# A change to a kernel

A Trainium2 kernel in Tile for eight cores. Each change is traced through the code before it is run; then its result is given, and at the end why.

## The inputs

From the reference program:

~~~python
D_MODEL = 1024
BATCH = 1
SEQ = 256
DEPTH = 2
CHUNK = 64
N_MIXERS = 2
N_HEADS = 16
HEAD_DIM = D_MODEL // N_HEADS
IDX_HEADS = 8
IDX_DIM = 64
TOPK_MAX = 256
Q_BLOCK = 128
ATTN_SPLITS = (D_MODEL, 2 * D_MODEL, 3 * D_MODEL,
               3 * D_MODEL + IDX_HEADS * IDX_DIM,
               3 * D_MODEL + IDX_HEADS * IDX_DIM + IDX_DIM)
ATTN_PROJ = 3 * D_MODEL + IDX_HEADS * IDX_DIM + IDX_DIM + IDX_HEADS
SSM_WIDTH = D_MODEL
SSM_GROUP = 16
SSM_GROUPS = SSM_WIDTH // SSM_GROUP
SSM_STATE = 64
SSM_GROUP_BLOCK = 16
D_FF = 2816
CONV_WIDTH = 3
EPS = 1e-6
kernel_name = 'hybrid_dsa_s5_convffn_adaln'
_drawn_inputs = setup_float32
def setup_float32(seed: int = 0) -> dict:
    key = jax.random.key(0)
    ks = jax.random.split(key, 24)
    f32 = jnp.float32
    n_attn = (DEPTH + 1) // 2
    n_ssm = DEPTH // 2
    G, P, GS = SSM_GROUPS, SSM_STATE, SSM_GROUP
    def nrm(k, shape, std):
        return std * jax.random.normal(k, shape, f32)
    lam_im_base = math.pi * jnp.arange(P, dtype=f32)
    return {
        'x': nrm(ks[0], (BATCH, SEQ, D_MODEL), 1.0),
        'c': nrm(ks[1], (BATCH, D_MODEL), 1.0),
        'mod_w': nrm(ks[2], (DEPTH, D_MODEL, 6 * D_MODEL), 0.5 * D_MODEL ** -0.5),
        'mod_b': nrm(ks[3], (DEPTH, 6 * D_MODEL), 0.02),
        'norm_mix_g': 1.0 + nrm(ks[4], (DEPTH, D_MODEL), 0.02),
        'norm_ffn_g': 1.0 + nrm(ks[5], (DEPTH, D_MODEL), 0.02),
        'attn_w_in': nrm(ks[6], (n_attn, D_MODEL, ATTN_PROJ), D_MODEL ** -0.5),
        'attn_w_out': nrm(ks[7], (n_attn, D_MODEL, D_MODEL), D_MODEL ** -0.5),
        'ssm_w_in': nrm(ks[8], (n_ssm, D_MODEL, SSM_WIDTH), D_MODEL ** -0.5),
        'ssm_lam_re': -0.5 + nrm(ks[9], (n_ssm, G, P), 0.01),
        'ssm_lam_im': lam_im_base + nrm(ks[10], (n_ssm, G, P), 0.01),
        'ssm_log_dt': jax.random.uniform(ks[11], (n_ssm, G), f32,
                                         minval=math.log(1e-3), maxval=math.log(1e-1)),
        'ssm_b_re': nrm(ks[12], (n_ssm, G, P, GS), (2.0 * GS) ** -0.5),
        'ssm_b_im': nrm(ks[13], (n_ssm, G, P, GS), (2.0 * GS) ** -0.5),
        'ssm_c_re': nrm(ks[14], (n_ssm, G, GS, P), 0.5),
        'ssm_c_im': nrm(ks[15], (n_ssm, G, GS, P), 0.5),
        'ssm_d': nrm(ks[16], (n_ssm, G, GS), 1.0),
        'ssm_w_glu': nrm(ks[17], (n_ssm, SSM_WIDTH, 2 * D_MODEL), SSM_WIDTH ** -0.5),
        'ffn_w_up': nrm(ks[18], (DEPTH, D_MODEL, 2 * D_FF), D_MODEL ** -0.5),
        'ffn_conv_w': nrm(ks[19], (DEPTH, CONV_WIDTH, 2 * D_FF), CONV_WIDTH ** -0.5),
        'ffn_conv_b': nrm(ks[20], (DEPTH, 2 * D_FF), 0.02),
        'ffn_w_down': nrm(ks[21], (DEPTH, D_FF, D_MODEL), D_FF ** -0.5),
        'final_g': 1.0 + nrm(ks[22], (D_MODEL,), 0.02),
    }
def setup_float32(seed=0):
    import zlib
    import numpy as np
    out = dict(_drawn_inputs(seed))
    spreads = {}
    factors = {'norm_mix_g': 2.717,
     'norm_ffn_g': 6.643,
     'ssm_lam_re': 200.0,
     'ffn_conv_b': 7.192,
     'final_g': 24.568,
     'ssm_lam_im': 64.0,
     'ssm_log_dt': 64.0,
     'ssm_b_re': 64.0,
     'ssm_b_im': 64.0,
     'ssm_c_re': 64.0,
     'ssm_c_im': 64.0}
    for name, (base, spread) in spreads.items():
        noise = np.random.default_rng([zlib.crc32(name.encode()), seed]).standard_normal(out[name].shape)
        drawn = base * np.exp(spread * noise) if base else spread * noise
        out[name] = __import__('jax').numpy.asarray(drawn.astype(out[name].dtype))
    for name, factor in factors.items():
        out[name] = (out[name] * factor).astype(out[name].dtype)
    return out
def setup_inputs():
    return {k: jnp.asarray(v).astype(jnp.bfloat16) for k, v in setup_float32(0).items()}
~~~

## The kernel

This version passes the check below. Parts that the changes do not touch are left out, as marked.

~~~python
import numpy as np
import ml_dtypes
from concourse import mybir, bass
BF = mybir.dt.bfloat16
F16 = mybir.dt.float16
F32 = mybir.dt.float32
ACT = mybir.ActivationFunctionType
ALU = mybir.AluOpType
AX = mybir.AxisListType
G8 = [list(range(8))]
ALLAX = ("core_a", "core_b", "hbm")
NEG = -1.0e30
EPS = 1e-6
LCH = 4
NCH = 64
# ... lines 16 to 31 left out
def _ap(t, off, dims):
    b = t[:]
    return bass.AP(b.tensor, b.offset + off, [list(b.ap[0])] + [list(d) for d in dims])
def kernel(tc, ins, outs):
    nc = tc.nc
    out = outs[0]
    V, S, T, P = nc.vector, nc.scalar, nc.tensor, nc.gpsimd
# ... lines 39 to 66 left out
    NF = f32c.shape[1]
# ... lines 68 to 73 left out
    c_f32 = nc.inline_tensor(f32c, name="c_f32")
# ... lines 75 to 77 left out
    es = ExitStack()
    with es:
# ... lines 80 to 86 stand in the diff
        def bank(dt=F32, pool=None):
# ... lines 88 to 93 stand in the diff
            tc.add_manual_dep(a.ins, b.ins.name, SYNC)
        paced = []
        def load(out, in_, pace=True):
            d = nc.sync.dma_start(out=out, in_=in_)
            if pace:
                if len(paced) >= 2:
                    after(d, paced[-2])
                paced.append(d)
            return d
        def exchange(*moves):
            with tc.collective(replica_groups=G8, shared_outs=[m[1] for m in moves], sems=len(moves)) as cc:
                incs = []
                for (kind, o, i, pat), sem in zip(moves, cc.sems):
                    incs.append(cc.remote_dma_broadcast_einops(o, i, remote_sem=sem, **{kind: pat}))
                for (kind, o, i, pat), sem, inc in zip(moves, cc.sems, incs):
                    cc.wait_inc(sem, inc, acquire=[o])
        AG = "R p f -> S p R f"
        A2A = "R P S F -> S P R F"
        jobs = []
        def pump(n):
            while n and jobs:
                try:
                    next(jobs[0])
                    n -= 1
                except StopIteration:
                    jobs.pop(0)
        def drain(j):
            if j in jobs:
# ... lines 122 to 127 stand in the diff
        xo = sb([32, 1024], BF, "xo", "t2d")
        nc.scalar.dma_start(out=xo[:], in_=ins["x"][0])
        for i in range(2):
            nc.sync.dma_start(out=mw[0][:, 1024 * i:1024 * i + 1024], in_=ins["mod_w"][0][:, 1024 * i:1024 * i + 1024])
        bfk = sb([128, 256], BF, "bfk")
        nc.scalar.dma_start(out=bfk[:], in_=c_bf[:, :])
# ... lines 134 to 152 stand in the diff
            load(wqkv[:, i], awin[:, :, bass.ds(pid * 128 + 1024 * i, 128)])
        admt = sb([32, 256], F32, "admt")
# ... lines 155 to 159 left out
        bre = ins["ssm_b_re"][0].rearrange("g p c -> p g c")
        bim = ins["ssm_b_im"][0].rearrange("g p c -> p g c")
        nc.sync.dma_start(out=bA[0:64], in_=bre)
# ... lines 163 to 168 stand in the diff
        gmask = f32k[:, 32:40]
        jrow = f32k[:, 40:40 + NCH]
        selT = f32k[0:32, 40 + NCH:168 + NCH]
        hmask = f32k[:, 168 + NCH:184 + NCH].rearrange("p (a h) -> p a h", a=2)
        pmask = f32k[:, 184 + NCH:186 + NCH]
        epst = sb([128, 1], F32, "epst")
        V.memset(epst[:], EPS)
        onesf = sb([128, 128], F32, "onesf")
        V.memset(onesf[:], 1.0 / 1024)
        onesb_ = sb([128, 128], BF, "onesb")
        V.memset(onesb_[:], 1.0 / 1024)
        onesb = onesb_[:]
        Oz = sb([128, 2, 8, LCH, 32], BF, "Oz")
# ... lines 182 to 184 left out
        cwT = sb([128, 3, 16], F32, "cwT")
# ... lines 186 to 199 left out
        rowsT = sb([128, 136], F32, "rowsT")
# ... lines 201 to 204 left out
        def mod_part(l, t0, t1, sp, pool=None):
            n = t1 - t0
            pm = bank(pool=pool)
            pv = pm[:, 0:2 * n].rearrange("p (t two) -> p t two", two=2)
            for t in range(n):
                T.matmul(pv[:, t, :], mw[l][:, (t0 + t) * 128:(t0 + t + 1) * 128], c2[:], start=True, stop=True)
            V.tensor_reduce(sp[:], pv, axis=AX.X, op=ALU.add)
# ... lines 212 to 215 left out
        xT = sb([128, 8, 32], F32, "xT")
# ... lines 217 to 223 left out
        exchange(("repeat", ev0[:], sp0[:], AG))
        def bct(a, n=8):
            return a.unsqueeze(2).to_broadcast([128, n, 32])
        def bck(a, n=8):
            return a.unsqueeze(1).to_broadcast([128, n, 32])
        def rstd_of(x, tag, precise=False):
# ... lines 230 to 254 stand in the diff
        NP_ = LCH + 1
        MAGIC = 12582912.0
        I2PI = float(np.float32(1.0 / (2 * np.pi)))
        TWOPI = 6.2831845
# ... lines 259 to 261 left out
        th = sb([128, 8], F32, "th")
        mag = sb([128, 8, NP_], F32, "mag")
# ... lines 264 to 274 stand in the diff
        def frac(dst, src, n):
            V.tensor_scalar(n, src, MAGIC, MAGIC, op0=ALU.add, op1=ALU.subtract)
            V.tensor_tensor(dst, src, n, op=ALU.subtract)
        def trig():
            lt = bank(BF, pp)
            T.transpose(lt[:, 0:8], lrow[:].rearrange("g a p -> g (a p)")[:, 0:128], idb[0:8, 0:8])
            T.transpose(lt[:, 8:16], lrow[:].rearrange("g a p -> g (a p)")[:, 128:256], idb[0:8, 0:8])
# ... lines 282 to 300 left out
            V.scalar_tensor_tensor(th[:], nn[:], -c2_, th[:], op0=ALU.mult, op1=ALU.add)
            yield
            V.scalar_tensor_tensor(th[:], nn[:], -float(np.float32(2 * np.pi - 6.28125 - np.float64(c2_))), th[:], op0=ALU.mult, op1=ALU.add)
            yield
            V.tensor_scalar(phi[:], th[:], I2PI, None, op0=ALU.mult)
            yield
            V.tensor_scalar(th[:], phi[:], float(LCH), None, op0=ALU.mult)
# ... lines 308 to 330 stand in the diff
            V.tensor_tensor(d1[:], lam[:, 0, :], lam[:, 0, :], op=ALU.mult)
            V.tensor_tensor(d2[:], lam[:, 1, :], lam[:, 1, :], op=ALU.mult)
            yield
            V.tensor_tensor(d1[:], d1[:], d2[:], op=ALU.add)
# ... lines 335 to 352 left out
            V.tensor_tensor(t1[:], t1[:], t2[:], op=ALU.add)
# ... lines 354 to 356 left out
            V.tensor_tensor(t3[:], t3[:], t4[:], op=ALU.subtract)
            yield
# ... lines 359 to 365 stand in the diff
            yield
            V.tensor_tensor(u1[:], bB[:], b16(cf[:, 1, :]), op=ALU.mult)
            yield
            V.tensor_tensor(bb[:, 1], bB[:], b16(cf[:, 0, :]), op=ALU.mult)
            yield
            V.tensor_tensor(u2[:], bA[:], b16(cf[:, 1, :]), op=ALU.mult)
# ... lines 372 to 389 left out
            for k in range(LCH):
                T.transpose(b[:, 128 * k:128 * k + 128], MT[:, k].rearrange("p g c -> p (g c)"), idb)
            bv = b[:, 0:512].rearrange("p (k c) -> p k c", k=LCH)
            V.tensor_copy(Mt_[:, :, 0:128], bv)
            yield
            V.tensor_copy(Mt_[:, :, 128:192], bv[:, :, 0:64])
            yield
# ... lines 397 to 438 stand in the diff
            for g in range(8):
                q = 32 * (g // 2)
                T.matmul(pkk[q:q + 32, 0:16 * LCH], bz[:, g, :], Wf[:, 0:LCH, g, :], start=(g % 2 == 0), stop=(g % 2 == 1))
            ksb = sb([128, LCH, 16], F32, "ksb")
            V.tensor_copy(ksb[:].rearrange("p k c -> p (k c)"), pkk[:, 0:16 * LCH])
            yield
            for k in range(LCH):
# ... lines 446 to 453 left out
            V.tensor_copy(ssin[0:64], css[0:64, 1, :])
            yield
            V.tensor_scalar(ssin[64:128], css[64:128, 1, :], -1.0, None, op0=ALU.mult)
            yield
            V.tensor_copy(rL[:], mag[:, :, LCH:LCH + 1].to_broadcast([128, 8, NCH]))
            yield
            V.memset(rL[:, :, 0:1], 0.0)
# ... lines 461 to 467 stand in the diff
        h32 = sb([128, 8, 32], F32, "h32")
        V.tensor_tensor(h32[:], xn[:], bct(m0[:]), op=ALU.mult)
        V.tensor_tensor(h32[:], h32[:], bct(mv(0, 0)), op=ALU.add)
        hown = sb([128, 2, 8, 32], F16, "hown")
        V.tensor_copy(hown[:, 0], h32[:])
# ... lines 473 to 483 stand in the diff
            for k in range(8):
                T.matmul(pw[0:32, 16:24], hown[:, i, k, :], widx[:, k, 576:584],
                         start=(i == 0 and k == 0), stop=(i == 1 and k == 7))
        tlo = sb([128, 5, 32], F32, "tlo")
        qik = sb([128, 4, 32], F32, "qik")
# ... lines 489 to 503 stand in the diff
        V.tensor_reduce(wsel[:], wtmp[:], axis=AX.X, op=ALU.add)
        selw = sb([128, 2, 32], F32, "selw")
        for a in range(2):
            V.tensor_scalar(selw[:, a, :], selm, wsel[:, a:a + 1], None, op0=ALU.mult)
        l_ = load(wqkv[:, 0], awin[:, :, bass.ds(pid * 128, 128)])
        after(l_, kv_)
        crow = sb([16, 352], BF, "crow")
        for h in range(2):
            nc.sync.dma_start(out=crow[6 * h:6 * h + 6, :], in_=ins["ffn_conv_w"].rearrange("l j c -> (l j) c")[:, bass.ds(pid * 352 + 2816 * h, 352)])
            nc.sync.dma_start(out=crow[12 + 2 * h:14 + 2 * h, :], in_=ins["ffn_conv_b"][:, bass.ds(pid * 352 + 2816 * h, 352)])
        crw = sb([128, 4, 64], BF, "crw")
        cre = ins["ssm_c_re"][0].rearrange("g c p -> (g c) p")
        cim = ins["ssm_c_im"][0].rearrange("g c p -> (g c) p")
        for i, src in enumerate((cre, cim, cim, cre)):
# ... lines 518 to 525 stand in the diff
        diagt = sb([64, 4, 128], F16, "diagt")
        nc.sync.dma_start(out=diagt[:], in_=c_diag[:, :, :])
        wout = sb([128, 8, 1024], BF, "wout", "wout")
        wo_ = ins["attn_w_out"][0].rearrange("(k p) c -> p k c", p=128)
        for i in range(4):
            load(wout[:, 2 * i:2 * i + 2], wo_[:, 2 * i:2 * i + 2])
        wup = [sb([128, 2, 8, 352], BF, f"wup{l}") for l in range(2)]
        wdn = [sb([128, 3, 1024], BF, f"wdn{l}", f"wdn{l}") for l in range(2)]
        def load_up(l):
            uw = ins["ffn_w_up"][l].rearrange("(k p) c -> p k c", p=128)
            for kh in range(2):
                for h in (1, 0):
                    load(wup[l][:, h, 4 * kh:4 * kh + 4, :], uw[:, 4 * kh:4 * kh + 4, bass.ds(pid * 352 + 2816 * h, 352)])
        def load_dn(l, gate):
            a = load(wdn[l][:, 0:2, :], ins["ffn_w_down"][l, 0:256, :].rearrange("(k p) c -> p k c", p=128))
            if gate is not None:
# ... lines 542 to 550 stand in the diff
        V.tensor_scalar(rl[:, 1, :], pl[1][:, 0:256], 0.0, None, op0=ALU.max)
        psc = bank()
# ... lines 553 to 555 left out
        V.tensor_tensor(work[:], psc[0:32, 0:256], admt[:], op=ALU.add)
        hv0 = hall0[:].rearrange("p r (k t) -> p r k t", k=8)
        kvs = sb([128, 3, 256], F16, "kvs")
# ... lines 559 to 566 left out
        S.copy(vT[:], pv_[:, 0:256])
        pq = bank()
        for k in range(8):
            T.matmul(pq[:, 0:256], wqkv[:, 0, k, :], hv0[:, :, k, :], start=(k == 0), stop=(k == 7))
        pvt = bank(F16)
        for kt in range(2):
# ... lines 573 to 595 stand in the diff
            V.tensor_copy(cwT[:, 0:2, :].rearrange("p a b -> p (a b)"), ct_[:, 0:32])
            yield
            V.tensor_copy(cwT[0:96, 2, :], ct_[0:96, 32:48])
            yield
            V.tensor_reduce(cws[:], cwT[:, :, 0:12].rearrange("p i (h l j) -> p i h l j", h=2, l=2), axis=AX.X, op=ALU.add)
            yield
        class Prep:
            def __init__(self, l):
                self.l = l
                self.dgs = sb([128, 3, 2, 3, 128], BF, f"dgs{l}", "dgs")
                self.zs = [[sb([128, 258], BF, f"zs{l}{i}{half}", f"zs{i}{half}") for half in range(2)] for i in range(3)]
# ... lines 607 to 609 left out
            def taps(self):
                l = self.l
# ... lines 612 to 618 stand in the diff
                V.tensor_copy(self.shb[:], mv(l, 3))
                yield
                pbz = bank(pool=pp)
                for i, n in enumerate(NT):
                    for half in range(2):
                        c = 2 * i + half
                        for k in range(8):
                            T.matmul(pbz[0:n, c:c + 1], wup[l][:, half, k, 128 * i:128 * i + n], self.shb[:, k:k + 1], start=(k == 0), stop=(k == 7))
                for i, n in enumerate(NT):
                    pz2 = pbz[0:n, 2 * i:2 * i + 2]
                    for half in range(2):
                        V.tensor_scalar(self.zs[i][half][0:n, 0:2], pbz[0:n, 2 * i + half:2 * i + half + 1].to_broadcast([n, 2]), -1.0, None, op0=ALU.mult)
# ... lines 631 to 633 left out
                for i, n in enumerate(NT):
                    V.tensor_tensor(self.bias[0:n, i, :], self.bias[0:n, i, :], cwT[0:n, i, 12 + l:16:2], op=ALU.add)
                    yield
# ... lines 637 to 662 stand in the diff
                        S.copy(qzv[64 * a:64 * a + 64, :, b, c0:c0 + 32], qav[64 * a:64 * a + 64, :, b, :])
                for t in range(4):
                    T.matmul(sv[t], diagt[:, t, :], distt[:], start=(t % 2 == 0), stop=False, skip_group_check=True)
                    for j in range(2):
                        T.matmul(sv[t], qz[:, 2 * t + j, :], kall_[:, 2 * t + j, :], start=False, stop=False, skip_group_check=True)
# ... lines 668 to 675 left out
        dg = sb([128, 4, 128], F16, "dg")
        pT = sb([128, 4, 2, 128], F16, "pT", "t2b")
# ... lines 678 to 688 stand in the diff
            pt = bank()
            for kt in range(2):
                T.matmul(pt[:, 128 * kt:128 * kt + 128], pr[:, t, 128 * kt:128 * kt + 128], dg[:, t, :], start=True, stop=True)
            (S.copy if t % 2 else V.tensor_copy)(pT[:, t].rearrange("p a c -> p (a c)"), pt[:, 0:256])
        def pvalue(t):
            for h in range(4):
                pr_, a = 2 * t + h // 2, h % 2
                for kt in range(2):
                    T.matmul(po[64 * a:64 * a + 64, 32 * pr_:32 * pr_ + 32],
                             vall[:, pr_, 128 * kt + 64 * a:128 * kt + 64 * a + 64],
                             pT[:, t, kt, 32 * h:32 * h + 32], start=(kt == 0), stop=(kt == 1))
            (V.tensor_copy if t % 2 else S.copy)(osb[:, 2 * t:2 * t + 2, :].rearrange("p a t -> p (a t)"), po[:, 64 * t:64 * t + 64])
        def proj(t):
            for k in (2 * t, 2 * t + 1):
                for m in range(8):
# ... lines 704 to 709 stand in the diff
                mod_reduce(ev1, 32, 16)
                prep0.scale()
# ... lines 712 to 724 left out
        def norm_exchange(x, m, tag, extra=(), mid=None):
# ... lines 726 to 730 left out
            hall = sb([128, 8, 256], BF, f"hall{tag}", {"f0": "vall", "s": "hall0", "f1": "kall_"}[tag])
            rall = sb([128, 8, 32], F32, f"rall{tag}", "rall")
            exchange(("repeat", hall[:], xm[:].rearrange("p k t -> p (k t)"), AG), ("repeat", rall[:], r[:], AG), *extra)
            return hall[:].rearrange("p r (k t) -> p r k t", k=8), rall[:].rearrange("p r t -> p (r t)")
        def ffn(x, l, prep, gate2, tag, mid=None, before=None, late=None):
            hv, ra = norm_exchange(x, prep.m, f"f{tag}", (), mid)
# ... lines 737 to 743 stand in the diff
                for k in range(8):
                    T.matmul(pz[0:n, 0:256], wup[l][:, half, k, 128 * i:128 * i + n], hv[:, :, k, :], start=(k == 0), stop=(k == 7))
                V.tensor_tensor(prep.zs[i][half][0:n, 2:258], pz[0:n, 0:256], ra[0:n], op=ALU.mult)
                pump(1)
            def conv(i, half):
# ... lines 749 to 753 left out
            def glu(i, pcs):
                n = NT[i]
                sg = wk.tile([128, 256], F32, name=f"sg{tag}{i}", tag="sg")
                S.activation(sg[0:n], pcs[0][0:n, 0:256], ACT.Silu, bias=prep.bias[0:n, i, 1:2])
                V.scalar_tensor_tensor(acts[0:n, i, :], pcs[1][0:n, 0:256], prep.bias[0:n, i, 0:1], sg[0:n], op0=ALU.add, op1=ALU.mult)
# ... lines 759 to 765 stand in the diff
                up(i, 0)
# ... lines 767 to 775 left out
            S.preload_act_table_set("natural_log_exp_and_others")
# ... lines 777 to 783 stand in the diff
                else:
                    V.tensor_scalar(dst, src, gate2[:, m_:m_ + 1], None, op0=ALU.mult)
            exchange(*[("rearrange", rv[h][:].rearrange("p r m t -> p r (m t)"), sd[h][:].rearrange("p r m t -> p r (m t)"), A2A) for h in range(2)])
# ... lines 787 to 799 left out
        wgl = ins["ssm_w_glu"][0].rearrange("(k p) c -> p k c", p=128)
        def mid0(g):
            load_dn(0, g)
# ... lines 803 to 812 stand in the diff
            for h in range(2):
                wglu.append(sb([128, 8, 1024], BF, f"wglu{h}", f"big{h}"))
                for i in range(4):
                    load(wglu[h][:, 2 * i:2 * i + 2], wgl[:, 2 * i:2 * i + 2, 1024 * h:1024 * h + 1024])
# ... lines 817 to 819 left out
        prep1 = Prep(1)
# ... lines 821 to 831 left out
        S.preload_act_table_set("gelu_apprx_tanh_and_others")
        pbu = bank()
        for k in range(8):
# ... lines 835 to 842 stand in the diff
        pu = bank()
        for k in range(8):
            T.matmul(pu[:, 0:256], wssm[:, k, :], hvs[:, :, k, :], start=(k == 0), stop=(k == 7))
        V.tensor_tensor(usb[:].rearrange("p s j -> p j s"), pu[:, 0:256].rearrange("p (j s) -> p j s", s=LCH),
                        ras.rearrange("p (j s) -> p j s", s=LCH), op=ALU.mult)
        V.tensor_scalar(usb[:], usb[:], bu[:], None, op0=ALU.add)
# ... lines 849 to 874 stand in the diff
            V.tensor_tensor(gcs[:, 1, 4 * hf:4 * hf + 4].rearrange("p g j -> p (g j)"), gs[:], sinT[:, cl], op=ALU.mult)
        px0 = state_in(0)
        px1 = state_in(1)
        for k in range(LCH):
            T.matmul(pyv[:, k:LCH, :], BD[:, k].rearrange("p g c -> p (g c)"), usb[:, 0:LCH - k, :], start=(k == 0), stop=False, skip_group_check=True)
        scan(0, px0)
        scan(1, px1)
        for hf in range(2):
            for a in range(2):
                for g in range(4 * hf, 4 * hf + 4):
                    q = 32 * (g // 2)
                    for t in range(LCH):
                        T.matmul(pyv[q:q + 32, t, 1:NCH], Oz[:, a, g, t, :], gcs[:, a, g, 0:NCH - 1], start=False,
                                 stop=(hf == 1 and a == 1 and g == 7 and t == LCH - 1), skip_group_check=True)
# ... lines 889 to 895 stand in the diff
            for half in (1, 0):
                for m in range(4 * hf, 4 * hf + 4):
                    for k in range(8):
                        T.matmul(pg[:, 128 * half + 32 * (m % 4):128 * half + 32 * (m % 4) + 32], wglu[half][:, k, 128 * m:128 * m + 128],
                                 yall[:, k, :], start=(k == 0), stop=(k == 7))
            tg = wk.tile([128, 4, 32], F32, name=f"tg{hf}", tag="tg")
            ms = slice(4 * hf, 4 * hf + 4)
            S.activation(tg[:], pg[:, 128:256].rearrange("p (m t) -> p m t", m=4), ACT.Tanh, scale=0.5)
            V.scalar_tensor_tensor(tg[:], tg[:], 1.0, pg[:, 0:128].rearrange("p (m t) -> p m t", m=4), op0=ALU.add, op1=ALU.mult)
            V.tensor_tensor(tg[:], tg[:], bct(gh[:, ms], 4), op=ALU.mult)
# ... lines 906 to 913 stand in the diff
        V.tensor_tensor(xg[:], x4[:], bct(gfin), op=ALU.mult)
        sq = wk.tile([128, 8, 32], BF, name="sqfin", tag="sq")
        S.activation(sq[:], x4[:], ACT.Square)
        bms = bank()
        for k in range(8):
            T.matmul(bms[0:32, 0:1], sq[:, k, :], onesb[:, 0:1], start=(k == 0), stop=(k == 7))
# ... lines 920 to 923 left out
        fo = sb([32, 2, 512], BF, "fo", "t2d")
# ... lines 925 to 932 left out
~~~

## The check

Each version is built for the chip and then run in the instruction-level simulator with its race detector on. The run must end, and the outputs must be finite and agree with the reference within bounds. A version can fail by a data race, a semaphore race, a deadlock, NaN or inf, wrong values, a read of memory that it has not written, or a refusal by the build. The simulator fills memory that was never written with NaN and refuses most reads of bytes that still belong to an earlier tile. Tile gives a tile its slot at its first write; tiles of one tag take their slots in the order in which the code first writes them, while other ready work may be reordered; a deadlock over slots is found when the kernel is built.

## Change 1, to the kernel above

~~~diff
--- before.py
+++ after.py
@@ -80,7 +80,8 @@
         es.enter_context(nc.allow_non_contiguous_dma(reason="small parameter loads"))
         es.enter_context(tc.manual_schedule(engines={mybir.EngineType.Activation, mybir.EngineType.SP, mybir.EngineType.PE, mybir.EngineType.DVE}))
         wp = es.enter_context(tc.sbuf_pool(name="wp", bufs=1))
-        ps = es.enter_context(tc.psum_pool(name="ps", bufs=7))
+        ps = es.enter_context(tc.psum_pool(name="ps", bufs=3))
+        p2 = es.enter_context(tc.psum_pool(name="p2", bufs=2))
         pp = es.enter_context(tc.psum_pool(name="pp", bufs=1))
         wk = es.enter_context(tc.sbuf_pool(name="wk", bufs=2))
         cnt = [0]
@@ -88,6 +89,9 @@
             cnt[0] += 1
             n = 512 if dt == F32 else 1024
             return (pool or ps).tile([128, n], dt, name=f"bk{cnt[0]}", tag="bank")
+        def banks2():
+            cnt[0] += 1
+            return p2.tile([128, 2, 512], F32, name=f"bb{cnt[0]}", tag="bank2")
         def sb(shape, dt, name, tag=None):
             return wp.tile(shape, dt, name=name, **({"tag": tag} if tag else {}))
         def after(a, b):
@@ -122,6 +126,12 @@
                 jobs.remove(j)
             for _ in j:
                 pass
+        wsrc = sb([128, 512], BF, "wsrc")
+        V.memset(wsrc[:], 0.0)
+        def warm(n):
+            b = bank(pool=pp)
+            for _ in range(n):
+                T.matmul(b[:], wsrc[:, 0:128], wsrc[:], start=True, stop=True)
         cT = sb([128, 1], BF, "cT")
         nc.sync.dma_start(out=cT[:], in_=ins["c"].rearrange("a p -> p a"))
         mw = [sb([128, 8192], BF, f"mw{l}", f"big{l}") for l in range(2)]
@@ -134,19 +144,19 @@
         rows = sb([128, 2, 128], BF, "rows")
         nc.scalar.dma_start(out=rows[0:96, 0, :], in_=ins["mod_b"].rearrange("l (k p) -> (l k) p", p=128))
         nc.scalar.dma_start(out=rows[0:16, 1, :], in_=ins["norm_mix_g"].rearrange("l (k p) -> (l k) p", p=128))
-        widx = sb([128, 8, 584], BF, "widx", "dgs")
-        awin = ins["attn_w_in"][0].rearrange("(k p) c -> p k c", p=128)
-        nc.sync.dma_start(out=widx[:], in_=awin[:, :, 3072:3656])
+        f32k = sb([128, NF], F32, "f32k")
+        nc.sync.dma_start(out=f32k[:], in_=c_f32[:, :])
         ldt = sb([128, 8], BF, "ldt")
         nc.sync.dma_start(out=ldt[:], in_=ins["ssm_log_dt"][0].partition_broadcast(128))
         lrow = sb([8, 4, 64], BF, "lrow")
         for i in range(2):
             nc.scalar.dma_start(out=lrow[:, i, :], in_=ins["ssm_lam_re"][0])
             nc.sync.dma_start(out=lrow[:, 2 + i, :], in_=ins["ssm_lam_im"][0])
-        f32k = sb([128, NF], F32, "f32k")
-        nc.sync.dma_start(out=f32k[:], in_=c_f32[:, :])
         nc.sync.dma_start(out=rows[16:32, 1, :], in_=ins["norm_ffn_g"].rearrange("l (k p) -> (l k) p", p=128))
         nc.sync.dma_start(out=rows[32:40, 1, :], in_=ins["final_g"].rearrange("(k p) -> k p", p=128))
+        widx = sb([128, 8, 584], BF, "widx", "dgs")
+        awin = ins["attn_w_in"][0].rearrange("(k p) c -> p k c", p=128)
+        nc.sync.dma_start(out=widx[:], in_=awin[:, :, 3072:3656])
         pid = nc.sync.partition_id()
         wqkv = sb([128, 3, 8, 128], BF, "wqkv", "wdn1")
         for i in (1, 2):
@@ -163,6 +173,8 @@
         nc.sync.dma_start(out=bA[64:128], in_=bim)
         nc.sync.dma_start(out=bB[0:64], in_=bim)
         nc.sync.dma_start(out=bB[64:128], in_=bre)
+        for i in range(2):
+            load(mw[0][:, 2048 + 2048 * i:4096 + 2048 * i], ins["mod_w"][0][:, 2048 + 2048 * i:4096 + 2048 * i])
         idb = bfk[:, 0:128]
         repb = bfk[0:32, 128:256]
         selm = f32k[:, 0:32]
@@ -230,25 +242,28 @@
             sq = wk.tile([128, 8, 32], F32 if precise else BF, name=f"sq{tag}", tag="xa" if precise else "sq")
             S.activation(sq[:], x[:], ACT.Square)
             b = bank()
-            for k in range(8):
-                T.matmul(b[:, 0:32], onesf[:] if precise else onesb, sq[:, k, :], start=(k == 0), stop=(k == 7))
+            if precise:
+                s1 = wk.tile([128, 32], F32, name=f"s1{tag}", tag="ln")
+                V.tensor_reduce(s1[:], sq[:].rearrange("p k t -> p t k"), axis=AX.X, op=ALU.add)
+                T.matmul(b[:, 0:32], onesf[:], s1[:], start=True, stop=True)
+            else:
+                for k in range(8):
+                    T.matmul(b[:, 0:32], onesb, sq[:, k, :], start=(k == 0), stop=(k == 7))
             ln = wk.tile([128, 32], F32, name=f"ln{tag}", tag="ln")
             S.activation(ln[:], b[:, 0:32], ACT.Ln, bias=epst[:])
             r = wk.tile([128, 32], F32, name=f"rs{tag}", tag="rs")
             S.activation(r[:], ln[:], ACT.Exp, scale=-0.5)
             if precise:
-                m = wk.tile([128, 32], F32, name=f"rm{tag}", tag="rm")
-                V.tensor_scalar(m[:], b[:, 0:32], EPS, None, op0=ALU.add)
                 q = wk.tile([128, 32], F32, name=f"rq{tag}", tag="rq")
                 V.tensor_tensor(q[:], r[:], r[:], op=ALU.mult)
-                V.tensor_tensor(q[:], q[:], m[:], op=ALU.mult)
+                V.scalar_tensor_tensor(q[:], b[:, 0:32], EPS, q[:], op0=ALU.add, op1=ALU.mult)
                 V.tensor_scalar(q[:], q[:], -0.5, 1.5, op0=ALU.mult, op1=ALU.add)
                 V.tensor_tensor(r[:], r[:], q[:], op=ALU.mult)
             return r
+        r0 = rstd_of(xT, "a0", precise=True)
         rt = bank(BF)
         T.transpose(rt[:, 0:96], rows[0:96, 0, :], idb[0:96, 0:96])
         T.transpose(rt[:, 96:112], rows[0:16, 1, :], idb[0:16, 0:16])
-        r0 = rstd_of(xT, "a0", precise=True)
         V.tensor_copy(rowsT[:, 0:112], rt[:, 0:112])
         xn = sb([128, 8, 32], F32, "xn")
         V.tensor_tensor(xn[:], xT[:], bck(r0[:]), op=ALU.mult)
@@ -264,11 +279,13 @@
         phi = sb([128, 8], F32, "phi")
         psi = sb([128, 8], F32, "psi")
         csp = sb([128, 2, 8 * NP_], F32, "csp")
-        css = sb([128, 2, 8 * NCH], F32, "css")
+        cang = [sb([128, 8 * NCH], F32, f"cang{a}", f"sd{a}") for a in range(2)]
+        ang = [sb([128, 8 * NCH], F32, f"ang{a}", f"w{a + 1}") for a in range(2)]
+        css = sb([128, 2, 8 * NCH], BF, "css")
         cosT = css[:, 0, :]
         sinT = css[:, 1, :]
         pw_ = sb([128, 2, 8, NP_], F32, "pw_")
-        ssin = sb([128, 8 * NCH], F32, "ssin")
+        ssin = sb([128, 8 * NCH], BF, "ssin")
         rL = sb([128, 8, NCH], F32, "rL")
         Mz = sb([128, 2, LCH, 192], BF, "Mz")
         BD = sb([128, LCH, 8, 16], BF, "BD")
@@ -308,23 +325,24 @@
             yield
             frac(psi[:], th[:], nn[:])
             yield
-            ang = wp.tile([128, 2, 8 * NCH], F32, name="ang", tag="vall")
-            for base, n, dst in ((phi, NP_, csp), (psi, NCH, css)):
+            for base, n, dst in ((phi, NP_, [csp[:, a, :] for a in range(2)]), (psi, NCH, [c[:] for c in cang])):
                 w = 8 * n
-                V.tensor_tensor(dst[:, 1, :].rearrange("p (g k) -> p g k", g=8), base[:].unsqueeze(2).to_broadcast([128, 8, n]),
+                V.tensor_tensor(dst[1].rearrange("p (g k) -> p g k", g=8), base[:].unsqueeze(2).to_broadcast([128, 8, n]),
                                 jrow[:, 0:n].unsqueeze(1).to_broadcast([128, 8, n]), op=ALU.mult)
                 yield
-                V.tensor_scalar(dst[:, 0, :], dst[:, 1, :], 0.25, None, op0=ALU.add)
+                V.tensor_scalar(dst[0], dst[1], 0.25, None, op0=ALU.add)
                 yield
                 for a in range(2):
-                    V.tensor_scalar(ang[:, a, 0:w], dst[:, a, :], MAGIC, MAGIC, op0=ALU.add, op1=ALU.subtract)
+                    V.tensor_scalar(ang[a][:, 0:w], dst[a], MAGIC, MAGIC, op0=ALU.add, op1=ALU.subtract)
                     yield
-                    V.tensor_tensor(dst[:, a, :], dst[:, a, :], ang[:, a, 0:w], op=ALU.subtract)
+                    V.tensor_tensor(dst[a], dst[a], ang[a][:, 0:w], op=ALU.subtract)
                     yield
         def b16(a):
             return a.unsqueeze(2).to_broadcast([128, 8, 16])
         def pairs(x):
             return x.rearrange("p (q b) c -> p q b c", b=2)
+        bb = sb([128, 2, 8, 16], F32, "bb")
+        Wf = sb([128, NP_, 8, 16], BF, "Wf")
         def ssm_prep():
             d1 = sb([128, 8], F32, "d1")
             d2 = sb([128, 8], F32, "d2")
@@ -359,7 +377,33 @@
             V.tensor_tensor(cf[:, 1, :], t3[:], rden[:], op=ALU.mult)
             V.tensor_scalar(bB[0:64], bB[0:64], -1.0, None, op0=ALU.mult)
             yield
-            bb = sb([128, 2, 8, 16], F32, "bb")
+            cb = bank(BF, pp)
+            T.transpose(cb[:, 0:128], crw[:].rearrange("p a f -> p (a f)")[:, 0:128], idb)
+            T.transpose(cb[:, 128:256], crw[:].rearrange("p a f -> p (a f)")[:, 128:256], idb)
+            cc = sb([128, 3, 8, 16], F32, "cc")
+            fl = lambda x: x.rearrange("p g c -> p (g c)")
+            V.tensor_copy(fl(cc[:, 1]), cb[:, 128:256])
+            yield
+            V.tensor_scalar(fl(cc[:, 2]), cb[:, 128:256], -1.0, None, op0=ALU.mult)
+            yield
+            V.tensor_copy(fl(cc[0:64, 0]), cb[0:64, 0:128])
+            yield
+            V.tensor_scalar(fl(cc[64:128, 0]), cb[64:128, 0:128], -1.0, None, op0=ALU.mult)
+            yield
+            w1 = sb([128, NP_, 8, 16], F32, "w1")
+            w2 = sb([128, NP_, 8, 16], F32, "w2")
+            def ozd(a, t):
+                return _ap(Oz, (a * 8 * LCH + t) * 32, [[2 * LCH * 32, 4], [LCH * 32 + 16, 2], [1, 16]])
+            for k in range(NP_):
+                P.tensor_tensor(w1[:, k], cc[:, 0], b16(pw_[:, 0, :, k]), op=ALU.mult)
+                P.tensor_tensor(w2[:, k], cc[:, 1], b16(pw_[:, 1, :, k]), op=ALU.mult)
+                P.tensor_tensor(Wf[:, k], w1[:, k], w2[:, k], op=ALU.subtract)
+            for k in range(1, NP_):
+                P.tensor_copy(ozd(0, k - 1), pairs(Wf[:, k]))
+                P.tensor_tensor(w1[:, k], cc[:, 2], b16(pw_[:, 0, :, k]), op=ALU.mult)
+                P.tensor_tensor(w2[:, k], cc[:, 0], b16(pw_[:, 1, :, k]), op=ALU.mult)
+                P.tensor_tensor(ozd(1, k - 1), pairs(w1[:, k]), pairs(w2[:, k]), op=ALU.subtract)
+            yield
             u1 = sb([128, 8, 16], F32, "u1")
             u2 = sb([128, 8, 16], F32, "u2")
             V.tensor_tensor(bb[:, 0], bA[:], b16(cf[:, 0, :]), op=ALU.mult)
@@ -397,42 +441,9 @@
             for b_ in range(2):
                 V.tensor_scalar(Mz[:, b_], Mt_[:], pmask[:, b_:b_ + 1], None, op0=ALU.mult)
                 yield
-            cb = bank(BF, pp)
-            T.transpose(cb[:, 0:128], crw[:].rearrange("p a f -> p (a f)")[:, 0:128], idb)
-            T.transpose(cb[:, 128:256], crw[:].rearrange("p a f -> p (a f)")[:, 128:256], idb)
-            cc = sb([128, 3, 8, 16], F32, "cc")
-            fl = lambda x: x.rearrange("p g c -> p (g c)")
-            V.tensor_copy(fl(cc[:, 1]), cb[:, 128:256])
-            yield
-            V.tensor_scalar(fl(cc[:, 2]), cb[:, 128:256], -1.0, None, op0=ALU.mult)
-            yield
-            V.tensor_copy(fl(cc[0:64, 0]), cb[0:64, 0:128])
-            yield
-            V.tensor_scalar(fl(cc[64:128, 0]), cb[64:128, 0:128], -1.0, None, op0=ALU.mult)
-            yield
-            Wf = sb([128, NP_, 8, 16], BF, "Wf")
-            w1 = sb([128, NP_, 8, 16], F32, "w1", "w1")
-            w2 = sb([128, NP_, 8, 16], F32, "w2", "w2")
-            for k in range(NP_):
-                V.tensor_tensor(w1[:, k], cc[:, 0], b16(pw_[:, 0, :, k]), op=ALU.mult)
-                yield
-                V.tensor_tensor(w2[:, k], cc[:, 1], b16(pw_[:, 1, :, k]), op=ALU.mult)
-                yield
-            for k in range(NP_):
-                V.tensor_tensor(Wf[:, k], w1[:, k], w2[:, k], op=ALU.subtract)
-                yield
-            def ozd(a, t):
-                return _ap(Oz, (a * 8 * LCH + t) * 32, [[2 * LCH * 32, 4], [LCH * 32 + 16, 2], [1, 16]])
-            for k in range(1, NP_):
-                P.tensor_copy(ozd(0, k - 1), pairs(Wf[:, k]))
-            for k in range(1, NP_):
-                V.tensor_tensor(w1[:, k], cc[:, 2], b16(pw_[:, 0, :, k]), op=ALU.mult)
-                yield
-                V.tensor_tensor(w2[:, k], cc[:, 0], b16(pw_[:, 1, :, k]), op=ALU.mult)
-                yield
-            for k in range(1, NP_):
-                V.tensor_tensor(ozd(1, k - 1), pairs(w1[:, k]), pairs(w2[:, k]), op=ALU.subtract)
-                yield
+            jobs.append(lags())
+            yield
+        def lags():
             V.tensor_copy(_ap(bz, 0, [[64, 4], [48, 2], [1, 16]]), pairs(bb[:, 0]))
             yield
             pkk = bank(pool=pp)
@@ -461,7 +472,7 @@
             yield
         j_trig = trig()
         jobs.append(j_trig)
-        pump(3)
+        pump(4)
         mod_reduce(ev0, 16, 0)
         m0 = sb([128, 8], F32, "m0")
         V.scalar_tensor_tensor(m0[:], mv(0, 1), 1.0, gmix(0), op0=ALU.add, op1=ALU.mult)
@@ -473,11 +484,13 @@
         V.tensor_tensor(hown[:, 1], h32[:], hown[:, 0], op=ALU.subtract)
         kid = sb([128, 8, 2, 64], BF, "kid")
         P.tensor_copy(kid[:], widx[:, :, 512:576].unsqueeze(2).to_broadcast([128, 8, 2, 64]))
+        pki = bank()
+        pkv = pki[:, 0:64].rearrange("p (two t) -> p two t", two=2)
         pi = bank()
-        piv = pi[:, 0:320].rearrange("p (m two t) -> p m two t", m=5, two=2)
+        piv = pi[:, 0:256].rearrange("p (m two t) -> p m two t", m=4, two=2)
         for m in (4, 0, 1, 2, 3):
             for k in range(8):
-                T.matmul(piv[:, m], kid[:, k].rearrange("p a c -> p (a c)") if m == 4 else widx[:, k, 128 * m:128 * m + 128],
+                T.matmul(pkv if m == 4 else piv[:, m], kid[:, k].rearrange("p a c -> p (a c)") if m == 4 else widx[:, k, 128 * m:128 * m + 128],
                          hown[:, :, k, :], start=(k == 0), stop=(k == 7))
         pw = bank()
         for i in range(2):
@@ -489,15 +502,18 @@
         kiv = sb([128, 32], F32, "kiv")
         kall = sb([128, 256], F32, "kall", "t1a")
         hall0 = sb([128, 8, 256], F16, "hall0", "hall0")
-        S.copy(tlo[:, 4, :], piv[:, 4, 1, :])
-        kv_ = V.tensor_tensor(kiv[:], piv[:, 4, 0, :], tlo[:, 4, :], op=ALU.add)
-        exchange(("repeat", kall[:].rearrange("p (r t) -> p r t", r=8), kiv[:], AG),
-                 ("repeat", hall0[:], hown[:, 0].rearrange("p k t -> p (k t)"), AG))
+        S.copy(tlo[:, 4, :], pkv[:, 1, :])
+        kv_ = V.tensor_tensor(kiv[:], pkv[:, 0, :], tlo[:, 4, :], op=ALU.add)
+        exchange(("repeat", hall0[:], hown[:, 0].rearrange("p k t -> p (k t)"), AG),
+                 ("repeat", kall[:].rearrange("p (r t) -> p r t", r=8), kiv[:], AG))
         S.copy(tlo[:, 0:4, :], piv[:, 0:4, 1, :])
         V.tensor_tensor(qik[:], piv[:, 0:4, 0, :], tlo[:, 0:4, :], op=ALU.add)
+        rt2 = bank(BF, pp)
+        T.transpose(rt2[:, 0:40], rows[0:40, 1, :], idb[0:40, 0:40])
         wi = sb([32, 8], F32, "wi")
         S.copy(wi[:], pw[0:32, 16:24])
         T.matmul(pw[:, 0:8], selT, wi[:], start=True, stop=True)
+        V.tensor_copy(rowsT[:, 112:136], rt2[:, 16:40])
         wtmp = sb([128, 2, 8], F32, "wtmp")
         V.tensor_tensor(wtmp[:], pw[:, 0:8].unsqueeze(1).to_broadcast([128, 2, 8]), hmask, op=ALU.mult)
         wsel = sb([128, 2], F32, "wsel")
@@ -518,8 +534,6 @@
             nc.sync.dma_start(out=crw[:, i, :], in_=src)
         dcol = sb([128, 1], BF, "dcol")
         nc.sync.dma_start(out=dcol[:], in_=ins["ssm_d"][0].rearrange("g c -> (g c)").unsqueeze(1))
-        for i in range(2):
-            load(mw[0][:, 2048 + 2048 * i:4096 + 2048 * i], ins["mod_w"][0][:, 2048 + 2048 * i:4096 + 2048 * i])
         distt = sb([64, 256], F16, "distt")
         for i in range(2):
             nc.sync.dma_start(out=distt[32 * i:32 * i + 32, :], in_=c_dist[bass.ds(pid * 32, 32), :])
@@ -542,9 +556,10 @@
                 after(a, gate)
             load(wdn[l][0:96, 2, :], ins["ffn_w_down"][l, 256:352, :])
         load_up(0)
-        pump(30)
+        pump(10)
         rl = sb([128, 2, 256], F32, "rl", "t2c")
-        pl = [bank() for _ in range(2)]
+        pl_ = banks2()
+        pl = [pl_[:, a, :] for a in range(2)]
         for a in range(2):
             T.matmul(pl[a][:, 0:256], qik[64 * a:64 * a + 64], kall[64 * a:64 * a + 64, :], start=True, stop=True)
         S.activation(rl[:, 0, :], pl[0][:, 0:256], ACT.Relu)
@@ -573,23 +588,19 @@
             T.transpose(pvt[:, 128 * kt:128 * kt + 128], vT[:, 128 * kt:128 * kt + 128], id16[:])
         S.copy(kvs[:, 1], pvt[:, 0:256])
         S.activation(kvs[:, 2], pq[:, 0:256], ACT.Copy, scale=0.125)
+        sp1 = sb([128, 32], F32, "sp1")
+        ev1 = sb([128, 8, 32], F32, "ev1")
+        mod_part(0, 16, 48, sp1)
         kall_ = sb([128, 8, 256], F16, "kall_", "kall_")
         vall = sb([128, 8, 256], F16, "vall", "vall")
         qall = sb([128, 8, 32], F16, "qall")
-        S.preload_act_table_set("silu_and_others")
-        S.activation(csp[:], csp[:], ACT.Sin, scale=TWOPI)
-        S.activation(css[:], css[:], ACT.Sin, scale=TWOPI)
-        S.preload_act_table_set("natural_log_exp_and_others")
-        rt2 = bank(BF)
-        T.transpose(rt2[:, 0:40], rows[0:40, 1, :], idb[0:40, 0:40])
         exchange(("repeat", kall_[:], kvs[:, 0], AG),
                  ("repeat", vall[:], kvs[:, 1], AG),
-                 ("rearrange", qall[:], kvs[:, 2].rearrange("p (r t) -> p r t", r=8), A2A))
+                 ("rearrange", qall[:], kvs[:, 2].rearrange("p (r t) -> p r t", r=8), A2A),
+                 ("repeat", ev1[:], sp1[:], AG))
         NT = (128, 128, 96)
         cws = sb([128, 3, 2, 2], F32, "cws")
         def conv_rows():
-            V.tensor_copy(rowsT[:, 112:136], rt2[:, 16:40])
-            yield
             ct_ = bank(BF, pp)
             for i, n in enumerate(NT):
                 T.transpose(ct_[0:n, 16 * i:16 * i + 16], crow[:, 128 * i:128 * i + n], idb[0:16, 0:16])
@@ -612,7 +623,7 @@
                 for i, n in enumerate(NT):
                     for half in (1, 0):
                         for j in range(3):
-                            V.tensor_scalar(self.dgs[0:n, i, half, j, 0:n], idb[0:n, 0:n], cwT[0:n, i, 6 * half + 3 * l + j:6 * half + 3 * l + j + 1], None, op0=ALU.mult)
+                            S.activation(self.dgs[0:n, i, half, j, 0:n], idb[0:n, 0:n], ACT.Copy, scale=cwT[0:n, i, 6 * half + 3 * l + j:6 * half + 3 * l + j + 1])
                             yield
             def shift(self):
                 l = self.l
@@ -637,26 +648,32 @@
             def scale(self):
                 V.scalar_tensor_tensor(self.m[:], mv(self.l, 4), 1.0, gffn(self.l), op0=ALU.add, op1=ALU.mult)
         prep0 = Prep(0)
-        drain(j_trig)
-        jobs.append(conv_rows())
         j_taps = prep0.taps()
-        jobs.append(j_taps)
+        j_conv = conv_rows()
+        jobs.append(j_conv)
         j_ssm = ssm_prep()
         jobs.append(j_ssm)
         m8 = sb([32, 8], F32, "m8")
-        sp1 = sb([128, 32], F32, "sp1")
-        ev1 = sb([128, 8, 32], F32, "ev1")
         qzv = qz[:].rearrange("p (a b) c -> p a b c", b=2)
         qav = qall[:].rearrange("p (a b) t -> p a b t", b=2)
-        pS = [bank() for _ in range(2)]
-        sv = [pS[t // 2][:, 256 * (t % 2):256 * (t % 2) + 256] for t in range(4)]
+        pS = banks2()
+        sv = [pS[:, t // 2, 256 * (t % 2):256 * (t % 2) + 256] for t in range(4)]
         for r in range(8):
             V.max(out=m8[:], in_=work[:])
             pump(1)
+            if r == 2:
+                drain(j_trig)
+                S.preload_act_table_set("silu_and_others")
+                S.activation(csp[:], csp[:], ACT.Sin, scale=TWOPI)
+                for a in range(2):
+                    S.activation(css[:, a, :], cang[a][:], ACT.Sin, scale=TWOPI)
+                S.preload_act_table_set("natural_log_exp_and_others")
+            if r == 3:
+                drain(j_conv)
             V.match_replace(out=work[:], in_to_replace=m8[:], in_values=work[:], imm_value=-3.0e38)
-            if r == 5:
-                mod_part(0, 16, 48, sp1)
-                exchange(("repeat", ev1[:], sp1[:], AG))
+            if r == 6:
+                for _ in range(9):
+                    next(j_taps)
                 for b in range(2):
                     for a in range(2):
                         c0 = 32 * (2 * b + a)
@@ -678,11 +695,13 @@
         osb = sb([128, 8, 32], F16, "osb")
         for t in range(4):
             T.matmul(sv[t], repb, mb[:], start=False, stop=(t % 2 == 1), skip_group_check=True)
-        po = bank()
-        py = bank()
-        def soft(t):
+        pop = banks2()
+        po = pop[:, 0, :]
+        py = pop[:, 1, :]
+        def top(t):
             V.tensor_reduce(nmx[:, t:t + 1], sv[t], axis=AX.X, op=ALU.max, negate=True)
             S.activation(pr[:, t, :], sv[t], ACT.Exp, bias=nmx[:, t:t + 1], accum_out=sums[:, t:t + 1])
+        def soft(t):
             V.reciprocal(rs4[:, t:t + 1], sums[:, t:t + 1])
             V.tensor_scalar(dg[:, t, :], id16[:], rs4[:, t:t + 1], None, op0=ALU.mult)
         def flip(t):
@@ -704,6 +723,10 @@
                     T.matmul(py[:, 32 * m:32 * m + 32], wout[:, k, 128 * m:128 * m + 128], osb[:, k, :],
                              start=(k == 0 and m == 0), stop=(k == 7 and m == 7), skip_group_check=True)
         for t in range(7):
+            if t == 0:
+                top(0)
+            if t < 3:
+                top(t + 1)
             if t < 4:
                 soft(t)
             if t == 0:
@@ -737,7 +760,8 @@
             S.preload_act_table_set("silu_and_others")
             before()
             acts = sb([128, 3, 256], BF, f"act{tag}", "acts")
-            pd = [bank() for _ in range(4)]
+            pd = [banks2() for _ in range(2)]
+            pdv = lambda m_: pd[m_ // 4][:, (m_ // 2) % 2, 256 * (m_ % 2):256 * (m_ % 2) + 256]
             def up(i, half):
                 n = NT[i]
                 pz = bank()
@@ -759,7 +783,7 @@
             def down(i):
                 n = NT[i]
                 for m_ in range(8):
-                    T.matmul(pd[m_ // 2][:, 256 * (m_ % 2):256 * (m_ % 2) + 256], wdn[l][0:n, i, 128 * m_:128 * m_ + 128], acts[0:n, i, :],
+                    T.matmul(pdv(m_), wdn[l][0:n, i, 128 * m_:128 * m_ + 128], acts[0:n, i, :],
                              start=(i == 0 and m_ % 2 == 0), stop=(i == 2), skip_group_check=True)
             for i in range(3):
                 up(i, 1)
@@ -777,7 +801,7 @@
             sd = [sb([128, 8, 4, 32], BF, f"sd{tag}{h}", f"sd{h}") for h in range(2)]
             rv = [sb([128, 8, 4, 32], BF, f"rv{tag}{h}", f"rv{h}") for h in range(2)]
             for m_ in range(8):
-                src = pd[m_ // 2][:, 256 * (m_ % 2):256 * (m_ % 2) + 256].rearrange("p (r t) -> p r t", r=8)
+                src = pdv(m_).rearrange("p (r t) -> p r t", r=8)
                 dst = sd[m_ // 4][:, :, m_ % 4, :]
                 if m_ % 2:
                     S.activation(dst, src, ACT.Copy, scale=gate2[:, m_:m_ + 1])
@@ -803,10 +827,11 @@
             for i in range(3):
                 load(mw[1][:, 2048 * i:2048 * i + 2048], ins["mod_w"][1][:, 2048 * i:2048 * i + 2048])
             load(wssm[:], ins["ssm_w_in"][0].rearrange("(k p) c -> p k c", p=128))
+        drain(j_taps)
         def before0():
-            drain(j_taps)
             drain(prep0.shift())
-            pump(6)
+            warm(7)
+            pump(8)
         def late0():
             mod_part(1, 0, 48, sp2, pp)
             exchange(("repeat", ev2[:], sp2[:], AG))
@@ -835,8 +860,9 @@
             T.matmul(pbu[:, 0:1], wssm[:, k, :], shs[:, k:k + 1], start=(k == 0), stop=(k == 7))
         V.tensor_copy(bu[:], pbu[:, 0:1])
         prep1.scale()
-        drain(j_ssm)
-        jobs.append(prep1.taps())
+        while jobs:
+            pump(1)
+        drain(prep1.taps())
         usb = sb([128, LCH, NCH], BF, "usb")
         gcs = sb([128, 2, 8, NCH], BF, "gcs")
         ysb = sb([128, 8, 32], BF, "ysb")
@@ -849,26 +875,24 @@
         pyy = bank()
         pyv = pyy[:, 0:256].rearrange("p (t j) -> p t j", t=LCH)
         def state_in(hf):
-            px = [bank(), bank()]
+            px = banks2()
             for b in range(2):
                 for a in range(2):
                     for gg in range(2):
                         g = 4 * hf + 2 * b + gg
                         q = 32 * (g // 2)
                         for s_ in range(LCH):
-                            T.matmul(px[b][:, 128 * a + 64 * gg:128 * a + 64 * gg + 64], Mz[q:q + 32, gg, LCH - 1 - s_, 64 * a:64 * a + 128], usb[q:q + 32, s_, :],
+                            T.matmul(px[:, b, 128 * a + 64 * gg:128 * a + 64 * gg + 64], Mz[q:q + 32, gg, LCH - 1 - s_, 64 * a:64 * a + 128], usb[q:q + 32, s_, :],
                                      start=(s_ == 0), stop=(s_ == LCH - 1))
             return px
         def scan(hf, px):
             cl = slice(256 * hf, 256 * hf + 256)
-            xa = wk.tile([128, 256], F32, name=f"xa{hf}", tag="xa")
-            xb = wk.tile([128, 256], F32, name=f"xb{hf}", tag="xb")
-            gs = wk.tile([128, 256], F32, name=f"gs{hf}", tag="gs")
-            for b in range(2):
-                hs = slice(128 * b, 128 * b + 128)
-                cb2 = slice(256 * hf + 128 * b, 256 * hf + 128 * b + 128)
-                V.tensor_tensor(xa[:, hs], px[b][:, 0:128], cosT[:, cb2], op=ALU.mult)
-                V.tensor_tensor(xb[:, hs], px[b][:, 128:256], ssin[:, cb2], op=ALU.mult)
+            xa = wk.tile([128, 256], BF, name=f"xa{hf}", tag="xab")
+            xb = wk.tile([128, 256], BF, name=f"xb{hf}", tag="xbb")
+            gs = wk.tile([128, 256], BF, name=f"gs{hf}", tag="gs")
+            v2 = lambda x: x.rearrange("p (b f) -> p b f", b=2)
+            V.tensor_tensor(v2(xa[:]), px[:, :, 0:128], v2(cosT[:, cl]), op=ALU.mult)
+            V.tensor_tensor(v2(xb[:]), px[:, :, 128:256], v2(ssin[:, cl]), op=ALU.mult)
             V.tensor_tensor(xa[:], xa[:], xb[:], op=ALU.add)
             V.tensor_tensor_scan(gs[:], rL[:].rearrange("p g j -> p (g j)")[:, cl], xa[:], 0.0, op0=ALU.mult, op1=ALU.add)
             V.tensor_tensor(gcs[:, 0, 4 * hf:4 * hf + 4].rearrange("p g j -> p (g j)"), gs[:], cosT[:, cl], op=ALU.mult)
@@ -889,7 +913,6 @@
         S.activation(ysb[:].rearrange("p d (j s) -> p s (d j)", s=LCH), pyv, ACT.Gelu_apprx_tanh)
         yall = sb([128, 8, 32], BF, "yall")
         exchange(("rearrange", yall[:], ysb[:], A2A))
-        pump(40)
         x3 = sb([128, 8, 32], F32, "x3")
         for hf in range(2):
             pg = bank()
@@ -906,8 +929,8 @@
             V.tensor_tensor(x3[:, ms], tg[:], x2[:, ms], op=ALU.add)
         S.preload_act_table_set("natural_log_exp_and_others")
         def before1():
-            pump(100)
             drain(prep1.shift())
+            warm(7)
         rv1 = ffn(x3, 1, prep1, mv(1, 5), "1", before=before1)
         x4 = gather_sum(rv1, x3, "1")
         xg = sb([128, 8, 32], BF, "xg")
~~~

### Trace

1. The diff, hunk by hunk.
- Pools: `ps` 7→3, new `p2` with two slots of two banks, `pp` 1.
- `wsrc`/`warm` are new; `warm` uses a `pp` bank.
- `f32k`, `widx` and the second part of `mw[0]` are loaded in another order.
- `rstd_of`: the precise path reduces first and then does one matmul; `r0` moves ahead of `rt`.
- `cang` (tags `sd0/sd1`), `ang` (tags `w1/w2`), and `css`, `ssin` in BF.
- trig loop works on lists; `bb`, `Wf` move outward; `cb/cc/Wf/Oz` move earlier, `Wf/Oz` onto `P`; the tail becomes `lags`.
- `pump(3)`→`pump(4)`, `pump(30)`→`pump(10)`.
- `pki` is split off `pi`; the first exchange is reordered; `rt2` moves to `pp` and earlier.
- `mod_part(0,16,48)` and the `ev1` exchange move earlier; Sin and the drains move into the `r` loop.
- taps move to `S`; `top` is split from `soft`.
- `pl`, `pS`, `pop`, `pd`, `px` become two-bank tiles; scan temporaries become BF.
- drains change; `pump(40)` and `pump(100)` go.

2. Banks: 3 + 2·2 + 1 = 8, and 7 + 1 = 8 before. A bank is 512 fp32, so `[128, 2, 512]` is exactly two. The total fits.

3. Can the `p2` slots close a cycle? First writes: `pl_` slot 0, `pS` slot 1, `pop` slot 0, `pd[0]`, `pd[1]`, `px0`, `px1`, then the second ffn. `pop` needs `pl_` released, whose readers are the two `rl` lines, far earlier. `pd` is first written in `down(0)`, after scores and projection were read. `px0/px1` need `pd` read by the `sd` copies, also earlier. No wait points forward.

4. Can the three `ps` slots close one? `pki`, `pi`, `pw` fill all three, and are read by `tlo`, `kiv`, `qik`, `wi`, `wtmp`. No fourth `ps` bank is written until `psc`, since `rt2` goes to `pp` and `pl_` to `p2`. Later `pq`, `pvt` and `pm` reuse slots whose readers come earlier on S or V. In ffn, `up` and `conv` need one `pz` and two `pcs` at a time by the printed lines; the exact interleaving is left out. `pyy` is held while only `px` from `p2` is opened. Closed as far as printed.

5. Do the sub-bank indices still match? `pdv`: m_=0 gives tile 0 bank 0 column 0; m_=3 gives tile 0 bank 1 column 256; m_=7 gives tile 1 bank 1 column 256. `start` on even `m_` opens each bank once, and the odd group, as before, finds clear bits. The PSUM page of the Trainium skill gives this idiom: `first_mm` only on the first matmul of a bank, disjoint columns after. For `sv`, t=3 gives bank 1, column 256. In `scan`, `px[:, :, 0:128]` runs b=0,1, with group 4hf+2b+gg at 128b+64gg, matching `v2(cosT[:, cl])`. Two banks are read by one vector instruction, with only one PSUM input; the other is SBUF.

6. Does `top(t+1)` collide with a read of `sv[t]`? V reduces `sv[1]` while S may read `sv[0]`, same bank of one tile. Same-bank pairs of two engines in a tile are serialized, and it is not a cycle: reduce 0, exp 0, reduce 1, exp 1. At t=0 `top(0)` and `top(1)` precede `soft(0)`; at t=2 `top(3)`; `soft(3)` follows.

7. `rstd_of` precise: `s1` and `ln` share tag `ln` with two slots; `s1` is written, used by the matmul, and released. The sum over partitions of the k-sums is the same total, times 1/1024. `scalar_tensor_tensor` computes (b+EPS)·r², one PSUM operand. Correct.

8. Trig and its shared slots. Who writes `cang` before Sin? The printed pumps give 4+10+3 = 17 steps, then `drain(j_trig)` at r==2, then both Sin calls. Trig prints 5+12 = 17 yields plus hidden ones, so `j_ssm` cannot begin before Sin. `ang` is 8·64·4 = 2048 B against `w1` 5·128·4 = 2560 B; `w1` is first written after trig is drained. `cang` (2048 B) equals `sd` (8·4·32·2 = 2048 B), released after Sin, long before `sd0`. Closed.

9. `rt2` in `pp`: bufs 1, and trig's `lt` sits there. Its V copy into `rowsT` precedes trig's next pump. If `lt` had a read after the fourth yield, PE would wait on V and V on PE. Lines 282 to 300 are left out; the extra step in `pump(4)` may carry the last `lt` read, but no printed line confirms it. Left open.

10. `cb` in `pp`, live over three yields. `shift` and `late0`'s `mod_part(..., pp)` would hang if either fell inside that span. Before `before0`, printed pumps give `j_ssm` r=4..7, four steps (r=3 goes to conv, drained there at once). `cb` comes after the first yield, the hidden block 335 to 352, and the yields after `t3` and `bB`, so `shift` probably falls ahead of it. Then `warm(7)`, which needs only `pbz` free, then `pump(8)`. Where `late0` falls is left out. No printed line puts it inside the span.

11. Taps: at r==6 `next(j_taps)` nine times, of at least 18 yields, after `cwT` was written by `drain(j_conv)` at r==3. `ACT.Copy` with a per-partition scale is a legal operand form, an ACTIVATE taking scale as a `[128,1]` pointer, by the ScalarE page. `dgs0` takes `widx`'s slot; `widx` was last read by `kid` and the `pw` matmuls, before. The rest is drained before `before0`.

12. P instructions: `w1`, `w2`, `Wf`, `cc`, `pw_`, `Oz` are all SBUF; `cb` in PSUM is read by V only. Pool-to-Pool reuse of `w1[:, k]` keeps the same partitions per core, and Tile orders it. `Oz` is written on its diagonal blocks with the same expression as before.

13. `lags` uses `bb`, `Wf`, now outer names; `bz`, `BD`, `mag`, `css` must be outer too, and lines 446 to 453 are left out. `while jobs: pump(1)` runs `j_ssm`, which appends `lags`, then `lags` itself. So `BD`, `ssin`, `rL` and `Mz` are written before the scan.

14. `ev1`: `mod_part(0,16,48)` reads `mw[0]` columns 2048 to 6143; the two moved loads cover exactly 2048..6143. Four moves, `sems=len(moves)` = 4, each with its own wait. `rowsT[:, 112:136]` comes from transposed rows 16 to 39, loaded earlier.

15. Precision: cos, sin, `xa`, `gs` in BF add roughly 0.4 % rounding per factor in one SSM branch; `gcs` was already BF when matmuls read it. Does the builder refuse `tensor_tensor_scan` with a BF output? The Trainium skill does not say, and DVE computes in fp32 internally. SBUF shrinks: `css` −2048, `ssin` −1024, `wsrc` +1024.

16. Forecast. No certain fault appears. The riskiest accesses are the single `pp` bank around `rt2` and `cb`: nothing printed shows a forward wait, though hidden lines decide the counts. The bf16 scan output is the next risk. The riskiest new read that the text does close is `css` from `cang`, closed by `drain(j_trig)` before the Sin calls. A pass is the likelier result.

Verdict before the run: it passes the check (chance of passing: 68 in 100).

### Result

The version passed the check.

## Why change 1 passed

A near version deadlocked:

~~~text
concourse.bass_interp.DeadlockException: Deadlock detected!
Tile ang_406 (needed by I-519, InstTensorScalarPtr from kernel.py::336) is waiting for a slot of tag 'vall' of pool 'wp' (bufs=1); all of that tag's slots are held by vall_493.
If the tiles on a line above must be live at the same time, raise bufs= for their tag or give some of them another tag.
Core 0, ins I-520, InstMatchReplace from kernel.py::672 deadlocked waiting for instruction I-519, InstTensorScalarPtr from kernel.py::336 to start in instruction I-520
Core 0, ins I-521, InstTensorTensor from kernel.py::338 deadlocked waiting for instruction I-519, InstTensorScalarPtr from kernel.py::336 to complete in instruction I-521
[cut]
~~~

From that version to this one (the hunks that bear on the fault; one other is left out):

~~~diff
--- before.py
+++ after.py
@@ -280,5 +280,6 @@
         psi = sb([128, 8], F32, "psi")
         csp = sb([128, 2, 8 * NP_], F32, "csp")
-        cang = sb([128, 2, 8 * NCH], F32, "cang", "kall_")
+        cang = [sb([128, 8 * NCH], F32, f"cang{a}", f"sd{a}") for a in range(2)]
+        ang = [sb([128, 8 * NCH], F32, f"ang{a}", f"w{a + 1}") for a in range(2)]
         css = sb([128, 2, 8 * NCH], BF, "css")
         cosT = css[:, 0, :]
@@ -325,16 +326,15 @@
             frac(psi[:], th[:], nn[:])
             yield
-            ang = wp.tile([128, 2, 8 * NCH], F32, name="ang", tag="vall")
-            for base, n, dst in ((phi, NP_, csp), (psi, NCH, cang)):
+            for base, n, dst in ((phi, NP_, [csp[:, a, :] for a in range(2)]), (psi, NCH, [c[:] for c in cang])):
                 w = 8 * n
-                V.tensor_tensor(dst[:, 1, :].rearrange("p (g k) -> p g k", g=8), base[:].unsqueeze(2).to_broadcast([128, 8, n]),
+                V.tensor_tensor(dst[1].rearrange("p (g k) -> p g k", g=8), base[:].unsqueeze(2).to_broadcast([128, 8, n]),
                                 jrow[:, 0:n].unsqueeze(1).to_broadcast([128, 8, n]), op=ALU.mult)
                 yield
-                V.tensor_scalar(dst[:, 0, :], dst[:, 1, :], 0.25, None, op0=ALU.add)
+                V.tensor_scalar(dst[0], dst[1], 0.25, None, op0=ALU.add)
                 yield
                 for a in range(2):
-                    V.tensor_scalar(ang[:, a, 0:w], dst[:, a, :], MAGIC, MAGIC, op0=ALU.add, op1=ALU.subtract)
+                    V.tensor_scalar(ang[a][:, 0:w], dst[a], MAGIC, MAGIC, op0=ALU.add, op1=ALU.subtract)
                     yield
-                    V.tensor_tensor(dst[:, a, :], dst[:, a, :], ang[:, a, 0:w], op=ALU.subtract)
+                    V.tensor_tensor(dst[a], dst[a], ang[a][:, 0:w], op=ALU.subtract)
                     yield
         def b16(a):
~~~

The easiest place to break was the scratch of the trig job. The change cuts `pump(30)` to `pump(10)` and finishes the job only at `drain(j_trig)` inside the `r` loop, after the exchange that fills `vall`.

The near version still had `ang = wp.tile([128, 2, 8 * NCH], F32, name="ang", tag="vall")`. Its message says `ang_406`, needed by I-519, waits for a `vall` slot held by `vall_493`. I-520, a MatchReplace, waits for I-519 to start. `vall` is released only after `pvalue` reads it. That closes the circle: `pvalue` reads `pT`, which `V.tensor_copy` fills for even `t` later in the code than I-519, and the message shows V keeping its order, with I-520 waiting for I-519 to start. The rule is stated under the check and in the message: a slot is taken at first write, and `bufs=1` gives one.

In the kernel before the change the tag was safe because `pump(3)` and `pump(30)` preceded the exchange.

Here `ang` is `f"w{a + 1}"` and `cang` is `f"sd{a}"`. `w1`/`w2` are written by `ssm_prep`, behind trig in `jobs`; `sd0`/`sd1` are written in `ffn`, after the Sin calls read `cang`. So `ang` and `cang` are written before those other tenants of their slots and wait for none of them. `cang` also left `kall_`, filled by the same exchange; the printed part of the message does not name that tag.

The trace in hindsight. The forecast was right. Step 8 decided it: `ang` (2048 B) fits `w1` (2560 B), `cang` equals `sd` (2048 B), and later tenants come after trig is drained. It did not say why the old tag `vall` would have failed, and step 16 ranked the `pp` bank above this place. Step 1 misnames one item, calling the exchange of `hall0` and `kall` the first, although the exchange of `ev0` stands before it. Steps 9 and 10 rested on left-out lines, with "shift probably falls ahead of it" a guess; the successful build and run settle that neither `rt2` nor `cb` closes a cycle in `pp`. Step 4 rested on left-out lines for `pz` and the conv banks, also settled for slots. Step 15's doubt about the BF scan output is settled for builder and simulator; chip behaviour was not run.

To carry over. When a job's steps are delayed past an exchange, check every single-slot tag its scratch shares: the other tenant must not be first written earlier and held by work queued behind the scratch's first write.
